# Reducing the PEER product-key candidate set from 256 to 112 pairs, and recovering row and column from the packed position

A Trainium2 kernel in raw Bass, reviewed for correctness before it was run.

## The reference

~~~python
import math
import jax
import jax.numpy as jnp
from jax import lax
import numpy as np
D_MODEL = 1024
BATCH = 1
SEQ = 512
DEPTH = 2
GRID_W = 64
CTX_LEN = 256
NORM_EPS = 1e-6
HEAD_DIM = D_MODEL // 16
GLA_HEADS = 4
GLA_DV = HEAD_DIM
GLA_DK = HEAD_DIM // 2
GLA_GATE_RANK = 16
GLA_TAU = 16.0
GLA_CHUNK = 64
NAT_HEADS = 4
NAT_DH = HEAD_DIM
NAT_WIN_R = 8
NAT_WIN_C = 16
DIFF_HEADS = 4
DIFF_DH = HEAD_DIM
Q_BLOCK = 128
ROPE_BASE = 10000.0
PEER_HEADS = 8
PEER_NKEYS = 128
PEER_EXPERTS = PEER_NKEYS * PEER_NKEYS
PEER_QDIM = 128
PEER_HALF = PEER_QDIM // 2
PEER_TOPK = 16
PEER_TOKEN_BLOCK = 128
GLA_WIDTH = GLA_HEADS * GLA_DV
NAT_WIDTH = NAT_HEADS * NAT_DH
DIFF_WIDTH = DIFF_HEADS * 2 * DIFF_DH
MIX_WIDTH = GLA_WIDTH + NAT_WIDTH + DIFF_WIDTH
PROJ_SIZES = (GLA_HEADS * GLA_DK, GLA_HEADS * GLA_DK, GLA_WIDTH, GLA_WIDTH, GLA_GATE_RANK, GLA_GATE_RANK,
              NAT_WIDTH, NAT_WIDTH, NAT_WIDTH, DIFF_WIDTH, DIFF_WIDTH, DIFF_WIDTH)
PROJ_WIDTH = sum(PROJ_SIZES)
kernel_name = "hybrid_gla_natten_diffattn_peer_dit"
def rms_norm(x, g):
    xf = x.astype(jnp.float32)
    y = xf * lax.rsqrt(jnp.mean(xf * xf, axis=-1, keepdims=True) + NORM_EPS)
    return (y * g.astype(jnp.float32)).astype(x.dtype)
def modulate(x, g, shift, scale):
    return rms_norm(x, g) * (1 + scale) + shift
def heads(t, n):
    return t.reshape(t.shape[:-1] + (n, t.shape[-1] // n))
def flip(t):
    return jnp.flip(t, axis=1)
def split_proj(p):
    points = np.cumsum(PROJ_SIZES)[:-1].tolist()
    return jnp.split(p, points, axis=-1)
def head_rms(o, g):
    of = o.astype(jnp.float32)
    of = of * lax.rsqrt(jnp.mean(of * of, axis=-1, keepdims=True) + NORM_EPS)
    return of.reshape(of.shape[:-2] + (-1,)) * g.astype(jnp.float32)
def gla_scan(q, k, v, g, s0):
    B, L, H, K = q.shape
    V = v.shape[-1]
    n = L // GLA_CHUNK
    def to_chunks(t):
        return t.reshape(B, n, GLA_CHUNK, H, t.shape[-1]).transpose(1, 0, 3, 2, 4).astype(jnp.float32)
    qc, kc, vc, gc = (to_chunks(t) for t in (q, k, v, g))
    mask = jnp.tril(jnp.ones((GLA_CHUNK, GLA_CHUNK), dtype=bool))[:, :, None]
    def step(s, inp):
        qi, ki, vi, gi = inp
        b = jnp.cumsum(gi, axis=2)
        diff = b[:, :, :, None, :] - b[:, :, None, :, :]
        decay = jnp.exp(jnp.where(mask, diff, -jnp.inf))
        a = jnp.einsum('bhik,bhjk,bhijk->bhij', qi, ki, decay)
        o = jnp.einsum('bhij,bhjv->bhiv', a, vi) + jnp.einsum('bhik,bhkv->bhiv', qi * jnp.exp(b), s)
        b_last = b[:, :, -1, :]
        s_new = jnp.exp(b_last)[..., None] * s + jnp.einsum(
            'bhjk,bhjv->bhkv', ki * jnp.exp(b_last[:, :, None, :] - b), vi)
        return s_new, o
    s_fin, o = lax.scan(step, s0.astype(jnp.float32), (qc, kc, vc, gc))
    o = o.transpose(1, 0, 3, 2, 4).reshape(B, L, H, V)
    return o, s_fin
def gla_final_state(k, v, g):
    b = jnp.cumsum(g.astype(jnp.float32), axis=1)
    w = jnp.exp(b[:, -1:] - b)
    return jnp.einsum('blhk,blhv->bhkv', k.astype(jnp.float32) * w, v.astype(jnp.float32))
def gla_inputs(p, gate_up, gate_b):
    q = heads(p[0], GLA_HEADS) * GLA_DK ** -0.5
    k = heads(p[1], GLA_HEADS)
    v = heads(p[2], GLA_HEADS)
    g_f = heads(jax.nn.log_sigmoid((p[4] @ gate_up[0] + gate_b[0]).astype(jnp.float32)) / GLA_TAU, GLA_HEADS)
    g_b = heads(jax.nn.log_sigmoid((p[5] @ gate_up[1] + gate_b[1]).astype(jnp.float32)) / GLA_TAU, GLA_HEADS)
    return q, k, v, g_f, g_b
def gla_output(o, r, norm_g):
    return (head_rms(o, norm_g) * jax.nn.silu(r.astype(jnp.float32))).astype(r.dtype)
def gla_mix(p, pc, gate_up, gate_b, norm_g, need_ctx):
    q, k, v, g_f, g_b = gla_inputs(p, gate_up, gate_b)
    qc, kc, vc, gc_f, gc_b = gla_inputs(pc, gate_up, gate_b)
    s_f = gla_final_state(kc, vc, gc_f)
    s_b = gla_final_state(flip(kc), flip(vc), flip(gc_b))
    o = gla_scan(q, k, v, g_f, s_f)[0] + flip(gla_scan(flip(q), flip(k), flip(v), flip(g_b), s_b)[0])
    y = gla_output(o, p[3], norm_g)
    if not need_ctx:
        return y, None
    zero = jnp.zeros_like(s_f)
    oc = gla_scan(qc, kc, vc, gc_f, zero)[0] + flip(gla_scan(flip(qc), flip(kc), flip(vc), flip(gc_b), zero)[0])
    return y, gla_output(oc, pc[3], norm_g)
def neighbourhood_attention(q, k, v, kc, vc, rpb):
    B, S, H, d = q.shape
    rows = S // GRID_W
    wr = min(NAT_WIN_R, rows)
    r = jnp.arange(rows)
    row_start = jnp.clip(r - wr // 2, 0, rows - wr)
    row_idx = row_start[:, None] + jnp.arange(wr)[None, :]
    cidx = jnp.arange(GRID_W)
    col_start = jnp.clip(cidx - NAT_WIN_C // 2, 0, GRID_W - NAT_WIN_C)
    col_mask = (cidx[None, :] >= col_start[:, None]) & (cidx[None, :] < col_start[:, None] + NAT_WIN_C)
    dr = row_idx - r[:, None] + NAT_WIN_R - 1
    dc = jnp.clip(cidx[None, :] - cidx[:, None] + NAT_WIN_C - 1, 0, 2 * NAT_WIN_C - 2)
    bias = rpb[:, dr[:, None, :, None], dc[None, :, None, :]].astype(jnp.float32)
    scale = d ** -0.5
    qg = q.reshape(B, rows, GRID_W, H, d)
    kg = k.reshape(B, rows, GRID_W, H, d)[:, row_idx]
    vg = v.reshape(B, rows, GRID_W, H, d)[:, row_idx]
    s_win = jnp.einsum('brchd,brjkhd->bhrcjk', qg, kg).astype(jnp.float32) * scale + bias[None]
    s_win = jnp.where(col_mask[:, None, :], s_win, -jnp.inf)
    s_ctx = jnp.einsum('brchd,bmhd->bhrcm', qg, kc).astype(jnp.float32) * scale
    n_win = wr * GRID_W
    s = jnp.concatenate([s_win.reshape(B, H, rows, GRID_W, n_win), s_ctx], axis=-1)
    p = jax.nn.softmax(s, axis=-1).astype(v.dtype)
    p_win = p[..., :n_win].reshape(B, H, rows, GRID_W, wr, GRID_W)
    p_ctx = p[..., n_win:]
    o = jnp.einsum('bhrcjk,brjkhd->brchd', p_win, vg) + jnp.einsum('bhrcm,bmhd->brchd', p_ctx, vc)
    return o.reshape(B, S, H * d)
def softmax_attention(q, k, v):
    s = jnp.einsum('bqhd,bkhd->bhqk', q, k).astype(jnp.float32) * q.shape[-1] ** -0.5
    p = jax.nn.softmax(s, axis=-1).astype(v.dtype)
    return jnp.einsum('bhqk,bkhd->bqhd', p, v)
def rope_1d(x, pos):
    half = x.shape[-1] // 2
    inv = ROPE_BASE ** (-jnp.arange(half, dtype=jnp.float32) / half)
    ang = pos.astype(jnp.float32)[:, None] * inv[None, :]
    cos = jnp.cos(ang)[None, :, None, :]
    sin = jnp.sin(ang)[None, :, None, :]
    x1 = x[..., :half].astype(jnp.float32)
    x2 = x[..., half:].astype(jnp.float32)
    return jnp.concatenate([x1 * cos - x2 * sin, x2 * cos + x1 * sin], axis=-1).astype(x.dtype)
def rope_axial(x, row, col):
    h = x.shape[-1] // 2
    return jnp.concatenate([rope_1d(x[..., :h], row), rope_1d(x[..., h:], col)], axis=-1)
def diff_inputs(p):
    q = p[9].reshape(p[9].shape[:-1] + (DIFF_HEADS, 2, DIFF_DH))
    k = p[10].reshape(p[10].shape[:-1] + (DIFF_HEADS, 2, DIFF_DH))
    v = heads(p[11], DIFF_HEADS)
    return q[..., 0, :], q[..., 1, :], k[..., 0, :], k[..., 1, :], v
def diff_core(q1, q2, k1, k2, v, lam):
    scale = q1.shape[-1] ** -0.5
    a1 = jax.nn.softmax(jnp.einsum('bqhd,bkhd->bhqk', q1, k1).astype(jnp.float32) * scale, axis=-1)
    a2 = jax.nn.softmax(jnp.einsum('bqhd,bkhd->bhqk', q2, k2).astype(jnp.float32) * scale, axis=-1)
    return jnp.einsum('bhqk,bkhe->bqhe', (a1 - lam * a2).astype(v.dtype), v)
def diff_attention_latent(q1, q2, k1, k2, v, k1c, k2c, vc, lam):
    B, S, H, d = q1.shape
    k1a = jnp.concatenate([k1c, k1], axis=1)
    k2a = jnp.concatenate([k2c, k2], axis=1)
    va = jnp.concatenate([vc, v], axis=1)
    nb = S // Q_BLOCK
    def to_blocks(t):
        return jnp.swapaxes(t.reshape(B, nb, Q_BLOCK, H, d), 0, 1)
    def attend(qs):
        return diff_core(qs[0], qs[1], k1a, k2a, va, lam)
    o = lax.map(attend, (to_blocks(q1), to_blocks(q2)))
    return jnp.swapaxes(o, 0, 1).reshape(B, S, H, 2 * d)
def token_mix(h, hc, row, col, w_in, gate_up, gate_b, gla_g, rpb, lam_vec, diff_g, lam_init, need_ctx):
    p = split_proj(h @ w_in)
    pc = split_proj(hc @ w_in)
    y_gla, yc_gla = gla_mix(p, pc, gate_up, gate_b, gla_g, need_ctx)
    nq, nk, nv = (heads(t, NAT_HEADS) for t in p[6:9])
    nqc, nkc, nvc = (heads(t, NAT_HEADS) for t in pc[6:9])
    y_nat = neighbourhood_attention(nq, nk, nv, nkc, nvc, rpb)
    lv = lam_vec.astype(jnp.float32)
    lam = jnp.exp(jnp.sum(lv[0] * lv[1])) - jnp.exp(jnp.sum(lv[2] * lv[3])) + lam_init
    q1, q2, k1, k2, dv = diff_inputs(p)
    q1c, q2c, k1c, k2c, dvc = diff_inputs(pc)
    q1, q2, k1, k2 = (rope_axial(t, row, col) for t in (q1, q2, k1, k2))
    o_diff = diff_attention_latent(q1, q2, k1, k2, dv, k1c, k2c, dvc, lam)
    y_diff = head_rms(o_diff, diff_g) * (1.0 - lam_init)
    y = jnp.concatenate([y_gla, y_nat.astype(h.dtype), y_diff.astype(h.dtype)], axis=-1)
    if not need_ctx:
        return y, None
    yc_nat = softmax_attention(nqc, nkc, nvc).reshape(hc.shape[:-1] + (NAT_WIDTH,))
    yc_diff = head_rms(diff_core(q1c, q2c, k1c, k2c, dvc, lam), diff_g) * (1.0 - lam_init)
    yc = jnp.concatenate([yc_gla, yc_nat.astype(hc.dtype), yc_diff.astype(hc.dtype)], axis=-1)
    return y, yc
def peer_ffn(h, wq, subkeys, u, v):
    B, L, D = h.shape
    hb = h.reshape(-1, PEER_TOKEN_BLOCK, D)
    def block(hx):
        tb = hx.shape[0]
        q = (hx @ wq).reshape(tb, PEER_HEADS, 2, PEER_HALF)
        s1 = jnp.einsum('thd,nd->thn', q[:, :, 0], subkeys[0]).astype(jnp.float32)
        s2 = jnp.einsum('thd,nd->thn', q[:, :, 1], subkeys[1]).astype(jnp.float32)
        v1, i1 = lax.top_k(s1, PEER_TOPK)
        v2, i2 = lax.top_k(s2, PEER_TOPK)
        cand = (v1[..., :, None] + v2[..., None, :]).reshape(tb, PEER_HEADS, -1)
        cid = (i1[..., :, None] * PEER_NKEYS + i2[..., None, :]).reshape(tb, PEER_HEADS, -1)
        top, pos = lax.top_k(cand, PEER_TOPK)
        eid = jnp.take_along_axis(cid, pos, axis=-1)
        gate = jax.nn.softmax(top, axis=-1)
        act = jax.nn.gelu(jnp.einsum('td,thkd->thk', hx, u[eid]).astype(jnp.float32))
        return jnp.einsum('thk,thkd->td', (gate * act).astype(hx.dtype), v[eid])
    return lax.map(block, hb).reshape(B, L, D)
def setup_inputs(seed: int = 0) -> dict:
    key = jax.random.key(seed)
    ks = jax.random.split(key, 21)
    D = D_MODEL
    def nrm(k, shape, s):
        return jax.random.normal(k, shape, jnp.float32) * s
    return {
        "x": nrm(ks[0], (BATCH, SEQ, D), 1.0),
        "c": nrm(ks[1], (BATCH, D), 1.0),
        "ctx": nrm(ks[2], (BATCH, CTX_LEN, D), 1.0),
        "c_ctx": nrm(ks[3], (D,), 1.0),
        "ada_w": nrm(ks[4], (DEPTH, D, 6 * D), 0.5 * D ** -0.5),
        "ada_b": nrm(ks[5], (DEPTH, 6 * D), 0.01),
        "norm1_g": 1.0 + nrm(ks[6], (DEPTH, D), 0.02),
        "norm2_g": 1.0 + nrm(ks[7], (DEPTH, D), 0.02),
        "w_in": nrm(ks[8], (DEPTH, D, PROJ_WIDTH), D ** -0.5),
        "gla_gate_up": nrm(ks[9], (DEPTH, 2, GLA_GATE_RANK, GLA_HEADS * GLA_DK), GLA_GATE_RANK ** -0.5),
        "gla_gate_b": 1.0 + nrm(ks[10], (DEPTH, 2, GLA_HEADS * GLA_DK), 0.1),
        "gla_norm_g": 1.0 + nrm(ks[11], (DEPTH, GLA_WIDTH), 0.02),
        "nat_rpb": nrm(ks[12], (DEPTH, NAT_HEADS, 2 * NAT_WIN_R - 1, 2 * NAT_WIN_C - 1), 0.1),
        "diff_lambda": nrm(ks[13], (DEPTH, 4, DIFF_DH), 0.1),
        "diff_norm_g": 1.0 + nrm(ks[14], (DEPTH, DIFF_WIDTH), 0.02),
        "w_out": nrm(ks[15], (DEPTH, MIX_WIDTH, D), MIX_WIDTH ** -0.5),
        "peer_wq": nrm(ks[16], (DEPTH, D, PEER_HEADS * PEER_QDIM), D ** -0.5),
        "peer_subkeys": nrm(ks[17], (DEPTH, 2, PEER_NKEYS, PEER_HALF), PEER_HALF ** -0.5),
        "peer_u": nrm(ks[18], (DEPTH, PEER_EXPERTS, D), D ** -0.5),
        "peer_v": nrm(ks[19], (DEPTH, PEER_EXPERTS, D), PEER_HEADS ** -0.5),
        "final_g": 1.0 + nrm(ks[20], (D,), 0.02),
    }
def reference(x, c, ctx, c_ctx, ada_w, ada_b, norm1_g, norm2_g, w_in, gla_gate_up, gla_gate_b, gla_norm_g,
              nat_rpb, diff_lambda, diff_norm_g, w_out, peer_wq, peer_subkeys, peer_u, peer_v, final_g):
    B, S, D = x.shape
    t = jnp.arange(S)
    row = t // GRID_W
    col = t % GRID_W
    xc = ctx
    for l in range(DEPTH):
        last = l == DEPTH - 1
        lam_init = 0.8 - 0.6 * math.exp(-0.3 * l)
        mod = jnp.split((jax.nn.silu(c) @ ada_w[l] + ada_b[l])[:, None, :], 6, axis=-1)
        mod_c = jnp.split(jax.nn.silu(c_ctx) @ ada_w[l] + ada_b[l], 6, axis=-1)
        h = modulate(x, norm1_g[l], mod[0], mod[1])
        hc = modulate(xc, norm1_g[l], mod_c[0], mod_c[1])
        y, yc = token_mix(h, hc, row, col, w_in[l], gla_gate_up[l], gla_gate_b[l], gla_norm_g[l],
                          nat_rpb[l], diff_lambda[l], diff_norm_g[l], lam_init, not last)
        x = x + mod[2] * (y @ w_out[l])
        h2 = modulate(x, norm2_g[l], mod[3], mod[4])
        x = x + mod[5] * peer_ffn(h2, peer_wq[l], peer_subkeys[l], peer_u[l], peer_v[l])
        if not last:
            xc = xc + mod_c[2] * (yc @ w_out[l])
            hc2 = modulate(xc, norm2_g[l], mod_c[3], mod_c[4])
            xc = xc + mod_c[5] * peer_ffn(hc2, peer_wq[l], peer_subkeys[l], peer_u[l], peer_v[l])
    return rms_norm(x, final_g)
_drawn_inputs = setup_inputs
def setup_inputs(seed=0):
    import zlib
    import numpy as np
    out = dict(_drawn_inputs(seed))
    spreads = {}
    factors = {'ada_b': 3.184,
     'norm1_g': 5.821,
     'norm2_g': 15.387,
     'gla_gate_b': 5.074,
     'gla_norm_g': 8.0,
     'nat_rpb': 8.0,
     'diff_lambda': 5.866,
     'diff_norm_g': 37.867,
     'final_g': 8.747}
    for name, (base, spread) in spreads.items():
        noise = np.random.default_rng([zlib.crc32(name.encode()), seed]).standard_normal(out[name].shape)
        drawn = base * np.exp(spread * noise) if base else spread * noise
        out[name] = jnp.asarray(drawn.astype(out[name].dtype))
    for name, factor in factors.items():
        out[name] = (out[name] * factor).astype(out[name].dtype)
    return out
~~~

## The kernel before

This version passed the check below.

Parts that the change does not touch are left out, as marked.

~~~python
from contextlib import ExitStack
from math import exp as _exp
import numpy as np
import concourse.bass as bass
from concourse import mybir
ALU = mybir.AluOpType
ACT = mybir.ActivationFunctionType
F32 = mybir.dt.float32
U8 = mybir.dt.uint8
U32 = mybir.dt.uint32
AX_X = mybir.AxisListType.X
P = 128
D = 1024
KD = D // P
DEPTH = 2
HIDDEN = 4
SEQ, CTX = 512, 256
CT, LT = CTX // P, SEQ // P
NT = CT + LT
TOK = NT * P
GRID_W = 64
EPS = 1e-6
GQ, GK, GV, GR, GG = 0, 128, 256, 512, 768
NQ, NK, NV = 800, 1056, 1312
DQ, DK, DV = 1568, 2080, 2592
PROJ = 3104
HEADS = 4
PROJ_CHUNKS = [(GQ, 512, True), (GR, 288, True), (NQ, 256, False), (NK, 512, True),
               (DQ, 512, False), (DK, 512, True), (DV, 512, True)]
LEVELS = [64, 32, 16, 8, 4, 2, 1]
NLEV = len(LEVELS) + 1
TAU = 16.0
PH, TOPK, NKEYS = 8, 16, 128
SLOTS = PH * TOPK
EXPERTS = NKEYS * NKEYS
ADA_PART = 2048
PROJ_RING = 2
RING = 8
NEG = -3.0e38
def lam_init(l):
    return 0.8 - 0.6 * _exp(-0.3 * l)
def shape_constants():
    t = np.arange(SEQ)
    inv = np.float32(10000.0) ** (-np.arange(16, dtype=np.float32) / np.float32(16))
    rope = np.zeros((SEQ, 2, 2, 2, 16), np.float32)
    for a, pos in enumerate((t // GRID_W, t % GRID_W)):
        ang = pos.astype(np.float32)[:, None] * inv[None, :].astype(np.float32)
        rope[:, 0, a, 0] = rope[:, 0, a, 1] = np.cos(ang)
        rope[:, 1, a, 0] = -np.sin(ang)
        rope[:, 1, a, 1] = np.sin(ang)
    j, i = np.arange(P)[:, None], np.arange(P)[None, :]
    levels = np.zeros((P, 2, NLEV, P), np.float32)
    for n, s in enumerate(LEVELS):
        same = j // (2 * s) == i // (2 * s)
        levels[:, 0, n] = same & (j // s % 2 == 0) & (i // s % 2 == 1)
        levels[:, 1, n] = same & (j // s % 2 == 1) & (i // s % 2 == 0)
    levels[:, :, NLEV - 1] = (i == j)[:, None]
    block = (np.arange(P)[:, None] // 32 == np.arange(256)[None, :] // 64).astype(np.float32)
    q, k = np.arange(P)[:, None] % GRID_W, np.arange(GRID_W)[None, :]
    start = np.clip(q - 8, 0, GRID_W - 16)
    window = np.where((k >= start) & (k < start + 16), 0.0, -1.0e30).astype(np.float32)
    iota = np.broadcast_to(np.arange(16, dtype=np.float32), (P, 16))
    return {
        "rope": rope.reshape(SEQ, 128), "levels": levels.reshape(P, 2 * NLEV * P),
        "small": np.concatenate([np.eye(P, dtype=np.float32), block, window, iota], axis=1),
    }
class Stage:
    def __init__(self, nc, name):
        self.nc, self.name, self.sems, self.gathers, self.stack = nc, name, [], [], ExitStack()
    def sem(self, name):
        s = self.stack.enter_context(self.nc.semaphore(f"{self.name}_{name}"))
        self.sems.append(s)
        return s
    def sb(self, name, shape, dt=F32):
        return self.stack.enter_context(self.nc.sbuf_tensor(f"{self.name}_{name}", shape, dt))
    def ps(self, name, shape):
        return self.stack.enter_context(self.nc.psum_tensor(f"{self.name}_{name}", shape, F32))
    def __enter__(self):
        return self
    def __exit__(self, *e):
        if e[0] is None:
            with self.nc.Block() as block:
                @block.sync
# ... lines 84 to 105 left out
class Chain:
    def __init__(self, eng, sem):
        self.eng, self.sem, self.count = eng, sem, 0
    def mark(self, ins):
        self.count += 1
        ins.then_inc(self.sem, 1)
        return self.count
    def hold(self, at):
        self.eng.wait_ge(self.sem, at)
    def __call__(self, ins):
        self.hold(self.mark(ins))
def load(eng, dst, src, sem):
    eng.dma_start(dst, src).then_inc(sem, 16)
# ... lines 119 to 122 left out
def ada_strips(nc, m, acc, w, k):
# ... lines 124 to 126 left out
    return mm
def ada_bias(eng, m, rows, part, sem):
    for strip in range(4):
        b = m.ada_b[0:1, ADA_PART * part + 512 * strip:ADA_PART * part + 512 * strip + 512]
        eng.dma_start(rows[32 * strip:32 * strip + 2], bass.AP(b.tensor, b.offset, [[0, 2], [1, 512]])).then_inc(sem, 16)
def ada_store(eng, m, rows, part, sem):
    for strip in range(4):
        at = ADA_PART * part + 512 * strip
        eng.dma_start(m.mods[0][:, at:at + 512], rows[32 * strip:32 * strip + 2]).then_inc(sem, 16)
def setup(nc, m, PR, HT, first_w, scratch):
    with Stage(nc, "setup") as st:
# ... lines 138 to 153 left out
        with nc.Block() as block:
# ... lines 155 to 168 left out
            def _(act):
# ... lines 170 to 176 left out
                act.wait_ge(m.rpb_in, 16)
                act.dma_start(m.rpb_pad, bcast(m.pad[:], 1, GRID_W)).then_inc(m.rpb_in, 16)
                for t in range(NT):
                    if t == 0:
# ... lines 181 to 210 left out
            def _(dve):
# ... lines 212 to 215 left out
                for strip in range(4):
                    for stream in range(2):
                        one = m.small[32 * strip:32 * strip + 2, 32 * strip + 1 - stream:32 * strip + 2 - stream]
                        nc.vector.tensor_copy(pick[32 * strip:32 * strip + 2, stream], stretch(one, P)).then_inc(picked, 1)
                dve.wait_ge(biases, 64)
                dve.wait_ge(used, KD)
# ... lines 222 to 229 left out
def mod_row(m, l, ctx, which):
    return m.mods[l].rearrange("s (w d) -> s w d", w=6)[ctx, which]
def norm_modulate(nc, m, l, gain, which, t0, t1, HT, st, block, ht, rows_of, H=None, after=None, ready=False):
    sc, sh, g, junk = rows_of[:, 0:2], rows_of[:, 2:4], rows_of[:, 4], rows_of[:, 5]
    stat = st.sb("stat", [P, 4, NT])
    own = H is None
    h = st.sb("h", [P, 2, D]) if own else H
    tr = st.ps("htr", [P, 2, 2, 512])
# ... lines 238 to 302 left out
    def _(pe):
        for i, t in enumerate(tiles):
# ... lines 305 to 311 left out
            mm.then_inc(trs, 1)
            if after is not None:
                after(pe, i)
def project(nc, m, l, HT, PR, w, scratch):
    last = l == DEPTH - 1
    first = l == 0
    WR, BANKS, AR = PROJ_RING, 3, 2
    t1 = NT - HIDDEN if last else NT
    EARLY = min(t1 - 1, BANKS)
    TABLES_AT = [[], [], [0, 1], [2, 3], [4, 5], [6], [7]]
    ADA_FROM, ADA_STEP, PARTS = NT + 2, 2, (1, 2)
    with Stage(nc, f"proj{l}") as st:
# ... lines 324 to 326 left out
        ht = st.sem("ht0"), st.sem("ht1")
        if first:
            ada, rows = st.sb("ada", [P, AR, ADA_PART]), st.sb("rows", [P, len(PARTS), 512])
            mod = st.ps("mod", [P, 512])
# ... lines 331 to 333 left out
            table_in, table_out, windowed = (st.sem(x) for x in ("tablein", "tableout", "windowed"))
        chunks = [x for x in PROJ_CHUNKS if x[2] or not last or t1 > CT]
        work = [(c, t) for c in range(len(chunks)) for t in range(t1) if chunks[c][2] or not last or t >= CT]
        kept = st.sem("kept")
        with nc.Block() as block:
            def product(pe, i):
# ... lines 340 to 344 left out
                if i == 0 or work[i - 1][0] != c:
                    if first and c < WR:
                        pe.wait_ge(m.first_w[c], 16)
                    else:
                        pe.wait_ge(ws[c % WR], 16 * (c // WR + (0 if first else 1)))
                if i >= BANKS:
                    pe.wait_ge(ev, i - BANKS + 1)
# ... lines 352 to 355 left out
            def early(pe, i):
                if 0 < i <= EARLY:
                    product(pe, i - 1)
            norm_modulate(nc, m, l, m.a["norm1_g"][l], 0, 0, t1, HT, st, block, ht, scratch, after=early, ready=first)
            def window_table(sp, n):
                if n == 0:
# ... lines 362 to 371 left out
            def _(sp):
                for c, (c0, wd, _) in enumerate(chunks):
                    if first and c < WR:
                        continue
                    if c >= WR:
                        sp.wait_ge(prods, sum(x[0] <= c - WR for x in work))
                    sp.dma_start(w[:, c % WR, :, 0:wd], m.w_in[l].rearrange("(k p) n -> p k n", p=P)[
                        :, :, c0:c0 + wd]).then_inc(ws[c % WR], 16)
                    if first:
                        for n in TABLES_AT[c]:
                            window_table(sp, n)
                if first:
                    sp.wait_ge(table_out, 16 * DEPTH * HEADS)
            @block.gpsimd
            def _(pool):
                if not first:
                    return
                for n in range(DEPTH * HEADS):
                    pool.wait_ge(table_in, 32 * (n + 1))
                    nc.gpsimd.tensor_tensor(table, table, bcast(m.window, 1, 14), ALU.add).then_inc(windowed, 1)
            ADA_N = len(PARTS) * KD if first else 0
            def ada_step(i):
# ... lines 394 to 405 left out
            def _(act):
                if not first:
                    for t in range(t1, NT):
                        act.dma_start(PR[:, t], m.pr[(t - t1) * P:(t - t1 + 1) * P]).then_inc(kept, 16)
                    act.wait_ge(kept, 16 * HIDDEN)
                    return
                for p, part in enumerate(PARTS):
                    ada_bias(act, m, rows[:, p], part, biases)
                for n in range(ADA_N):
                    if n >= AR:
                        act.wait_ge(used, n - AR + 1)
                    k, at = n % KD, ADA_PART * PARTS[n // KD]
                    act.dma_start(ada[:, n % AR], m.ada_w[0, k * P:(k + 1) * P, at:at + ADA_PART]).then_inc(adas[n % AR], 16)
                for p, part in enumerate(PARTS):
                    act.wait_ge(added, 4 * (p + 1))
                    ada_store(act, m, rows[:, p], part, stored)
# ... lines 422 to 437 left out
SMALL = P + 256 + GRID_W + 16
_INS = ["x", "c", "ctx", "c_ctx", "ada_w", "ada_b", "norm1_g", "norm2_g", "w_in", "gla_gate_up", "gla_gate_b",
        "gla_norm_g", "nat_rpb", "diff_lambda", "diff_norm_g", "w_out", "peer_wq", "peer_subkeys", "peer_u",
        "peer_v", "final_g"]
def build(nc, a, out, stop=None, keep=None):
# ... lines 443 to 448 left out
    m.mods = nc.dram_tensor("mods", (DEPTH, 2, 6 * D), F32, kind="Internal").ap()
    m.rpb_pad = nc.dram_tensor("rpb_pad", (DEPTH * HEADS * 15, GRID_W, P), F32, kind="Internal").ap()
    with ExitStack() as ctx:
        def sb(name, shape, dt=F32):
            return ctx.enter_context(nc.sbuf_tensor(name, shape, dt))
        m.pr = nc.dram_tensor("kept", (HIDDEN * P, PROJ), F32, kind="Internal").ap()
        m.bias = nc.dram_tensor("window_bias", (DEPTH, HEADS, P, 14 * GRID_W), F32, kind="Internal").ap()
# ... lines 456 to 461 left out
        m.rpb_in = ctx.enter_context(nc.semaphore("rpb_in"))
# ... lines 463 to 466 left out
        m.ug = [ctx.enter_context(nc.semaphore(f"u_rows{i}")) for i in range(RING)]
        m.vg = [ctx.enter_context(nc.semaphore(f"v_rows{i}")) for i in range(RING)]
        m.first_w = [ctx.enter_context(nc.semaphore(f"first_w{i}")) for i in range(PROJ_RING)]
# ... lines 470 to 473 left out
def layer(nc, m, l, stop, out):
    t0 = CT if l == DEPTH - 1 else 0
    with nc.sbuf_tensor(f"Y{l}", [P, NT, D], F32) as Y:
        with nc.sbuf_tensor(f"PR{l}", [P, NT, PROJ], F32) as PR:
            with nc.sbuf_tensor(f"HT{l}", [P, KD, TOK], F32) as HT, nc.sbuf_tensor(f"W{l}", [P, PROJ_RING, KD, 512], F32) as w:
# ... lines 479 to 492 left out
        experts(nc, m, l, t0, Y, out)
def bcast(ap, at, n):
    dims = [list(x) for x in ap.ap]
    return bass.AP(ap.tensor, ap.offset, dims[:at] + [[0, n]] + dims[at:])
def stretch(ap, n):
    dims = [list(x) for x in ap.ap]
    assert dims[-1][1] == 1
    return bass.AP(ap.tensor, ap.offset, dims[:-1] + [[0, n]])
def gla(nc, m, l, PR, Y):
# ... lines 502 to 504 left out
    with ExitStack() as ctx:
        def sb(name, shape):
            return ctx.enter_context(nc.sbuf_tensor(f"gla{l}_{name}", shape, F32))
        QT, KT = sb("QT", [P, TOK]), sb("KT", [P, TOK])
        B = sb("B", [P, 2, NT, P + 1])
        QW = sb("QW", [P, 2, TOK])
        S = sb("S", [P, 2, NT, 256])
        gla_gates(nc, m, l, PR, QT, KT, B, QW, S, orders)
        gla_scores(nc, m, l, t0, PR, Y, QT, KT, B, QW, S, orders)
def gla_gates(nc, m, l, PR, QT, KT, B, QW, S, orders):
    with Stage(nc, f"gates{l}") as st:
        up, brow, bcol = st.sb("up", [16, 2, P]), st.sb("brow", [2, P]), st.sb("bcol", [P, 2])
        GT = st.sb("GT", [16, 2, TOK])
        a, e, g = st.sb("a", [P, 2, TOK]), st.sb("e", [P, 2, TOK]), st.sb("g", [P, 2, TOK])
        ones, tot = st.sb("ones", [P, P]), st.sb("tot", [P, 2, NT])
        KW, KN = st.sb("KW", [P, 2, TOK]), st.sb("KN", [P, 2, NT, P])
        U = st.sb("U", [P, 2, 256])
        tr = st.ps("tr", [P, 2, 512])
        Z = st.ps("Z", [P, 2, 1024])
# ... lines 524 to 530 left out
        with nc.Block() as block:
# ... lines 532 to 572 left out
            def _(act):
# ... lines 574 to 586 left out
                for d in range(2):
                    act.wait_ge(args, d + 1)
                    first, second = B[:, d, :, 1 - d:P + 1 - d], a[:, d].rearrange("p (t s) -> p t s", s=P)
                    e3, g3 = (x[:, d].rearrange("p (t s) -> p t s", s=P) for x in (e, g))
                    nc.scalar.activation(e3, first, ACT.Exp, scale=1.0 / TAU).then_inc(expw, 1)
                    nc.scalar.activation(g3, second, ACT.Exp, scale=1.0 / TAU).then_inc(expw, 1)
                    nc.scalar.activation(tot[:, d], B[:, d, :, P], ACT.Exp, scale=1.0 / TAU).then_inc(expd, 1)
# ... lines 594 to 597 left out
            def _(dve):
# ... lines 599 to 604 left out
                for t in range(NT):
                    dve.wait_ge(trs, t + 1)
                    nc.vector.tensor_scalar(QT[:, t * P:(t + 1) * P], tr[:, t % 2, 0:P], 32 ** -0.5, None, ALU.mult).then_inc(evq, 1)
                    nc.vector.tensor_copy(GT[:, :, t * P:(t + 1) * P], tr[0:16, t % 2, 2 * P:4 * P].rearrange(
                        "p (d n) -> p d n", d=2)).then_inc(evg, 1)
                dve.wait_ge(bready, 1)
                for d in range(2):
                    dve.wait_ge(zs, d + 1)
                    nc.vector.tensor_scalar(g[:, d], Z[:, d, 0:TOK], bcol[:, d:d + 1], None, ALU.add).then_inc(zbs, 1)
                for d in range(2):
                    dve.wait_ge(lns, d + 1)
# ... lines 616 to 641 left out
def gla_scores(nc, m, l, t0, PR, Y, QT, KT, B, QW, S, orders):
    tiles = [(d, t) for d in range(2) for t in range(t0, NT)]
    n_dir = NT - t0
    BANKS = 6
    OPERANDS_AT, EVACUATE_AT = 1, 3
    with Stage(nc, f"glascore{l}") as st:
        masks = st.sb("masks", [P, 2, NLEV, P], U8)
        K = st.sb("K", [P, 3, NLEV - 1, P])
        QF = st.sb("QF", [P, NLEV - 1, P])
        Q = st.sb("Q", [P, 2, NLEV, HEADS, P])
        A = st.sb("A", [P, 2, HEADS, P])
        levels = A[:].rearrange("p b h i -> p (b h) i")
        sc = st.ps("sc", [P, BANKS, 512])
        O = st.ps("O", [P, 2, 512])
# ... lines 656 to 659 left out
        with nc.Block() as block:
# ... lines 661 to 667 left out
            def _(act):
                def decay(n):
                    F = K[:, n % 3]
# ... lines 671 to 674 left out
                def expand(n):
# ... lines 676 to 683 left out
                    for h, rows in enumerate(head_rows):
                        ins = nc.scalar.activation(Q[rows, n % 2, 0:NLEV - 1, h], QF[rows], ACT.Copy)
                    ins.then_inc(qexp, 1)
                decay(0)
                decay(1)
# ... lines 689 to 736 left out
            def _(dve):
                link = Chain(dve, chain)
                def difference(n, lv):
# ... lines 740 to 745 left out
                    nc.vector.tensor_tensor(K[:, n % 3, lv].rearrange("p (n s) -> p n s", s=2 * s),
                                            b, stretch(border, 2 * s), ALU.subtract).then_inc(subs, 1)
                def operands(n):
                    t = tiles[n][1]
                    dve.wait_ge(decays, n + 1)
                    if n:
                        dve.wait_ge(qexp, n)
                    nc.vector.tensor_tensor(QF[:], K[:, n % 3], bcast(QT[:, t * P:(t + 1) * P], 1, NLEV - 1),
                                            ALU.mult).then_inc(qf, 1)
                def evacuate(n):
# ... lines 756 to 769 left out
                for n, (d, t) in enumerate(tiles):
# ... lines 771 to 774 left out
                    for lv in range(NLEV):
# ... lines 776 to 778 left out
                        if lv < NLEV - 1:
                            s = LEVELS[lv]
                            into = level_half(into, s, 1 - d).rearrange("p (h n) s -> p h n s", h=HEADS)
                            mask = bcast(level_half(masks[:, d, lv], s, 1 - d), 1, HEADS)
                            src = sc[:, k % BANKS, 0:256].rearrange("p (h n s) -> p h n s", h=HEADS, s=s)
                        else:
                            into = A[:, n % 2]
                            mask = bcast(masks[:, d, lv], 1, HEADS)
                            src = sc[:, k % BANKS].rearrange("p (h i) -> p h i", h=HEADS)
                        if lv:
# ... lines 789 to 802 left out
def attention(nc, m, l, PR, Y, kind):
    diff = kind == "diff"
    maps = 2 if diff else 1
    last = l == DEPTH - 1
    CQ = 4 if diff else 2
    q0, k0, v0 = (DQ, DK, DV) if diff else (NQ, NK, NV)
    dv = 128 if diff else 64
    y0 = 512 if diff else 256
    tq = CT if last else 0
    units = [(t, h) for t in range(tq, NT) for h in range(HEADS)]
    keys = [TOK if t >= CT else CTX for t, _ in units]
    wide = [int(n == TOK) for n in keys]
    N = len(units)
    first_wide = wide.index(1)
    with Stage(nc, f"{kind}{l}") as st:
        QT, KT = st.sb("QT", [P, CQ, 2, TOK]), st.sb("KT", [P, CQ, TOK])
        E = st.sb("E", [P, 2, maps, TOK])
        AT = st.sb("AT", [P, 2, TOK])
        stat = st.sb("stat", [P, 3, 16])
        S = st.ps("S", [P, 2, 1024])
        tr = st.ps("tr", [P, 2, 512])
        O = st.ps("O", [P, 2, 512])
# ... lines 825 to 834 left out
        else:
            bias = st.sb("bias", [P, HEADS, 14, GRID_W])
            SB = st.sb("SB", [P, 2, SEQ])
            rope = st.sb("rope", [P, LT, P])
            r1, r2 = st.sb("r1", [P, 512]), st.sb("r2", [P, 512])
            G_STEPS = range(first_wide + 2, first_wide + 16, 2)
            SILU_AT, ROOT_AT = 1, G_STEPS[4]
# ... lines 842 to 847 left out
        with nc.Block() as block:
# ... lines 849 to 859 left out
            def _(pool):
# ... lines 861 to 868 left out
                for t in range(CT, NT):
                    cos = bcast(rope[:, t - CT, 0:64], 1, 8)
                    sin = rope[:, t - CT, 64:128].rearrange("p (a h f) -> p a h f", a=2, h=2)
                    for c0 in (DQ, DK):
# ... lines 873 to 875 left out
                        for half in range(2):
                            src = x.rearrange("p (g a h f) -> p g a h f", g=8, a=2, h=2)[:, :, :, 1 - half]
                            dst = r2[:].rearrange("p (g a h f) -> p g a h f", g=8, a=2, h=2)[:, :, :, half]
                            ins = nc.gpsimd.tensor_tensor(dst, src, bcast(sin[:, :, half], 1, 8), ALU.mult)
                        link(ins)
                        link(nc.gpsimd.tensor_tensor(x, r1[:], r2[:], ALU.add))
            @block.tensor
# ... lines 883 to 934 left out
            def _(act):
                for t in range(NT):
# ... lines 937 to 940 left out
                    for half in range(2):
                        rows = slice(64 * half, 64 * half + 64)
                        ins = nc.scalar.activation(QT[rows, :, half, t * P:(t + 1) * P],
                                                   S[rows, t % 2, 0:CQ * P].rearrange("p (c n) -> p c n", n=P),
                                                   ACT.Copy, scale=64 ** -0.5)
                    ins.then_inc(evq, 1)
                if diff:
                    act.wait_ge(lams, 1)
# ... lines 949 to 995 left out
            def _(dve):
# ... lines 997 to 1001 left out
                if diff:
# ... lines 1003 to 1008 left out
                    link(nc.vector.tensor_tensor(lamv[:, 4:5], lamv[:, 3:4], lamv[:, 2:3], ALU.subtract))
                    link(nc.vector.tensor_scalar(lamv[:, 5:6], lamv[:, 4:5], lam_init(l), None, ALU.subtract))
                def maxima(u):
                    t, h = units[u]
                    s, r, nk = u % 2, u % 3, keys[u]
                    for j in range(maps):
                        g = maps * u + j
                        dve.wait_ge(scores, g + 1)
                        if diff or not wide[u]:
                            nc.vector.tensor_reduce(stat[:, r, j:j + 1], S[:, g % 2, 0:nk], AX_X, ALU.max, negate=True).then_inc(negs, 1)
                            continue
                        link(nc.vector.tensor_reduce(stat[:, r, 2:3], S[:, g % 2, 0:CTX], AX_X, ALU.max))
                        if u < first_wide + HEADS:
                            dve.wait_ge(biases[h], 16)
                        first = 6 - 2 * (t - CT)
                        link(nc.vector.tensor_tensor_reduce(
                            out=SB[:, s], in0=S[:, g % 2, CTX:TOK], in1=bias[:, h, first:first + 8].rearrange("p r c -> p (r c)"),
                            scale=1.0, scalar=stat[:, r, 2:3], op0=ALU.add, op1=ALU.max, accum_out=stat[:, r, 3:4]))
                        nc.vector.tensor_scalar(stat[:, r, 0:1], stat[:, r, 3:4], -1.0, None, ALU.mult).then_inc(negs, 1)
                def combine(u):
                    s, r, nk = u % 2, u % 3, keys[u]
# ... lines 1030 to 1043 left out
                def final(u):
                    t, h = units[u]
                    dve.wait_ge(outs, u + 1)
                    nc.vector.tensor_scalar(Y[:, t, y0 + h * dv:y0 + (h + 1) * dv], O[:, u % 2, 0:dv], stat[:, u % 3, 8:9],
                                            None, ALU.mult).then_inc(oev, 1)
                done = None if diff else Chain(dve, g_chain)
                def gla_output(step):
                    o, n = Y[:, tq:NT, 0:256], n_out * HEADS
# ... lines 1052 to 1058 left out
                    elif step == 3:
                        dve.wait_ge(g_gains, 16)
                        done(nc.vector.tensor_tensor(o, o, bcast(g_gain[:], 1, n_out), ALU.mult))
                    elif step == 4:
                        dve.wait_ge(g_silus, 1)
# ... lines 1064 to 1067 left out
                    else:
                        for i in range(n_out):
                            oh = Y[:, tq + i, 0:256].rearrange("p (h v) -> p h v", v=64)
                            nc.vector.tensor_tensor(oh, oh, stretch(g_stat[:, 3, i * HEADS:(i + 1) * HEADS].rearrange(
                                "p (h o) -> p h o", o=1), 64), ALU.mult)
                maxima(0)
# ... lines 1074 to 1082 left out
                        if u >= 2:
                            dve.wait_ge(outs, u - 1)
                        nc.vector.tensor_copy(AT[:, u % 2, 512:TOK], tr[:, 1, 0:256]).then_inc(evb, 1)
                    if not diff and u >= 2:
                        final(u - 2)
                    if not diff and u in G_STEPS:
                        gla_output(G_STEPS.index(u))
                if not diff:
                    final(N - 2)
                    final(N - 1)
def key_place(ps, n, half):
    return ps[:, half, n % 2 * NKEYS:(n % 2 + 1) * NKEYS]
def key_scores(nc, pe, s, sems, ps, step, queries):
    if step:
        pe.wait_ge(sems.searched, 2 * step)
    for n in range(2 * step, 2 * step + 2):
        h = n % PH
        for half in range(2):
            rows = slice(64 * half, 64 * half + 64)
            mm = nc.tensor.matmul(key_place(ps, n, half), queries[rows, h],
                                  s.sub[rows], start=True, stop=True)
    mm.then_inc(sems.keyed, 1)
def search(nc, dve, link, s, sems, ps, n):
    h = n % PH
    dve.wait_ge(sems.keyed, n // 2 + 1)
    val, idx = s.val[:, :, h], s.idx[:, :, h]
    score = [key_place(ps, n, half) for half in range(2)]
    for half in range(2):
        ins = nc.vector.max(val[:, half, 0:8], score[half])
    at = link.mark(ins)
    yield
    link.hold(at)
    for half in range(2):
        nc.vector.max_index(idx[:, half, 0:8], val[:, half, 0:8], score[half])
        ins = nc.vector.match_replace(s.rest[:, half], val[:, half, 0:8], score[half], NEG)
    ins.then_inc(sems.searched, 1)
    yield
    dve.wait_ge(sems.searched, n + 1)
    for half in range(2):
        ins = nc.vector.max(val[:, half, 8:16], s.rest[:, half])
    at = link.mark(ins)
    yield
    link.hold(at)
    for half in range(2):
        nc.vector.max_index(idx[:, half, 8:16], val[:, half, 8:16], s.rest[:, half])
    cand = s.cand[:].rearrange("p (i j) -> p i j", j=TOPK)
    at = link.mark(nc.vector.tensor_tensor(cand, stretch(val[:, 0].rearrange("p (i o) -> p i o", o=1), TOPK),
                                           bcast(val[:, 1], 1, TOPK), ALU.add))
    yield
    link.hold(at)
    top, pos, rest = s.top[:, h], s.pos[:, h], s.rest[:].rearrange("p a b -> p (a b)")
    at = link.mark(nc.vector.max(top[:, 0:8], s.cand[:]))
    yield
    link.hold(at)
    nc.vector.max_index(pos[:, 0:8], top[:, 0:8], s.cand[:])
    at = link.mark(nc.vector.match_replace(rest, top[:, 0:8], s.cand[:], NEG))
    yield
    link.hold(at)
    at = link.mark(nc.vector.max(top[:, 8:16], rest))
    yield
    link.hold(at)
    at = link.mark(nc.vector.max_index(pos[:, 8:16], top[:, 8:16], rest))
    yield
    link.hold(at)
def select(nc, dve, link, s, sems, l, j, place):
    largest = s.top[:, :, 0:1]
    nc.vector.tensor_tensor(s.soft[:].rearrange("p (h k) -> p h k", k=TOPK), s.top[:], stretch(largest, TOPK),
                            ALU.subtract).then_inc(sems.shifted, 1)
    pos = s.pos[:].rearrange("p h k -> p (h k)")
    nc.vector.tensor_scalar(s.part[:, 0], pos, 4, None, ALU.logical_shift_right)
    at = link.mark(nc.vector.tensor_scalar(s.part[:, 1], pos, 15, None, ALU.bitwise_and))
    yield
    link.hold(at)
    nc.vector.tensor_copy(s.idxf[:], s.idx[:])
    at = link.mark(nc.vector.tensor_copy(s.partf[:], s.part[:]))
    yield
    HH = PH // 2
    for a in range(0, PH, HH):
        heads = slice(a * TOPK, (a + HH) * TOPK)
        for half in range(2):
            link.hold(at)
            at = link.mark(nc.vector.tensor_tensor(s.hot[:], stretch(s.partf[:, half, heads].rearrange("p (n o) -> p n o", o=1), TOPK),
                                                   bcast(s.iota, 1, HH * TOPK), ALU.is_equal))
            yield
            link.hold(at)
            hot = s.hot[:].rearrange("p (h k) j -> p h k j", h=HH)
            at = link.mark(nc.vector.tensor_tensor(hot, hot, bcast(s.idxf[:, half, a:a + HH], 2, TOPK), ALU.mult))
            yield
            link.hold(at)
            at = link.mark(nc.vector.tensor_reduce(s.sel[:, half, heads], s.hot[:], AX_X, ALU.add))
            yield
        link.hold(at)
        at = link.mark(nc.vector.scalar_tensor_tensor(out=s.sel[:, 2, heads], in0=s.sel[:, 0, heads], scalar=float(NKEYS),
                                                      in1=s.sel[:, 1, heads], op0=ALU.mult, op1=ALU.add))
        yield
        link.hold(at)
        at = link.mark(nc.vector.tensor_scalar(s.chosen[:, place, heads], s.sel[:, 2, heads], float(l * EXPERTS), None, ALU.add))
        yield
        link.hold(at)
        nc.vector.tensor_copy(s.expert[:, place, heads], s.chosen[:, place, heads]).then_inc(sems.chosen, 1)
    dve.wait_ge(sems.soft, j + 1)
    soft = s.soft[:].rearrange("p (h k) -> p h k", k=TOPK)
    at = link.mark(nc.vector.tensor_reduce(s.sums[:, 0], soft, AX_X, ALU.add))
    yield
    link.hold(at)
    at = link.mark(nc.vector.reciprocal(s.sums[:, 1], s.sums[:, 0]))
    yield
    link.hold(at)
    nc.vector.tensor_tensor(s.gate[:, place].rearrange("p (h k) -> p h k", k=TOPK), soft,
                            stretch(s.sums[:, 1].rearrange("p (h o) -> p h o", o=1), TOPK), ALU.mult).then_inc(sems.gated, 1)
def retrieve(nc, dve, link, s, sems, ps, l, j, place):
    for h in range(PH):
        yield from search(nc, dve, link, s, sems, ps, PH * j + h)
    yield from select(nc, dve, link, s, sems, l, j, place)
def softmax_exp(nc, act, s, sems, j):
    act.wait_ge(sems.shifted, j + 1)
    nc.scalar.activation(s.soft[:], s.soft[:], ACT.Exp).then_inc(sems.soft, 1)
def search_sems(st):
    sems = Model()
    sems.queries, sems.keyed, sems.searched, sems.shifted, sems.soft, sems.chosen, sems.gated, sems.chain = (
        st.sem(x) for x in ("queries", "keyed", "searched", "shifted", "soft", "chosen", "gated", "chain"))
    return sems
def experts(nc, m, l, t0, Y, out):
    tiles = list(range(NT - HIDDEN, NT)) + list(range(CT, NT - HIDDEN)) + list(range(t0, CT))
    T = len(tiles)
    n_heads = T * HEADS
    rstat = m.rstat
    GROUPS, GROUP = 32, 4
    RGROUPS = RING // GROUP
    u_rows, v_rows = (m.a[n].rearrange("l e d -> (l e) d") for n in ("peer_u", "peer_v"))
    more = l + 1 < DEPTH
    CW = 256
    CHUNKS = 6 * D // CW
    MOD_AT, MOD_ADD = [4, 10, 16, 22], [56, 104]
    STEP_AT, SIDE_AT = [0, 4, 8, 12], 8
    QUERIES_AT = [1, 5, 9, 13]
    EXPERTS_AT, WEIGHTS_AT, WTR_AT = 9, 2, 1
    LAG = RING
    OUT_AT, TURNED_AT = 28, 48
    AHEAD_AT = [76 + 4 * n for n in range(RING)]
    U_ALL, V_ALL = T * SLOTS, T * SLOTS
    FIRST_V = SLOTS + LAG
    TAIL = U_ALL - FIRST_V
    streams = [0, 1] if t0 < CT else [0]
    norm_streams = [0, 1] if t0 < CT else [1]
    with Stage(nc, f"experts{l}") as st:
# ... lines 1229 to 1237 left out
        HT = lent[:].rearrange("p (k n) -> p k n", n=TOK)
# ... lines 1239 to 1246 left out
        stat = st.sb("stat", [P, 3, NT])
        s.val, s.idx = st.sb("val", [P, 2, PH, TOPK]), st.sb("idx", [P, 2, PH, TOPK], U32)
        s.top, s.pos = st.sb("top", [P, PH, TOPK]), st.sb("pos", [P, PH, TOPK], U32)
        s.rest, s.cand = st.sb("rest", [P, 2, NKEYS]), st.sb("cand", [P, 256])
        sub_rows = s.cand[:, 0:NKEYS].rearrange("n (s d) -> n s d", s=2)
        s.idxf, s.part, s.partf = st.sb("idxf", [P, 2, PH, TOPK]), st.sb("part", [P, 2, SLOTS], U32), st.sb("partf", [P, 2, SLOTS])
        s.hot, s.sel = st.sb("hot", [P, SLOTS // 2, TOPK]), st.sb("sel", [P, 3, SLOTS])
        s.soft, s.sums = st.sb("soft", [P, SLOTS]), st.sb("sums", [P, 2, PH])
        s.chosen, s.expert, s.gate = st.sb("chosen", [P, 2, SLOTS]), st.sb("expert", [P, 2, SLOTS], U32), st.sb("gate", [P, 2, SLOTS])
# ... lines 1256 to 1295 left out
        WIDTHS = [240] * 12 + [PROJ - 12 * 240]
        ROWS_AT = 4 * (T - 1)
        units = [(c, i) for c in range(2) for i in range(HIDDEN - 1)] + [(c, HIDDEN - 1) for c in range(2)]
        units += [(c, i) for c in range(2, len(WIDTHS)) for i in range(HIDDEN)]
        EARLY_UNITS = 2 * (HIDDEN - 1)
        last_unit = {c: max(u for u, x in enumerate(units) if x[0] == c) for c in range(len(WIDTHS))}
        UNITS_AT = [11, 11, 12, 12, 13, 13] + [g for g in range(15, 32) for _ in range(2)]
        UNITS_AT = [(T - 1) * GROUPS + g for g in UNITS_AT]
        UNITS_AT += [T * GROUPS + 2 + 2 * n for n in range(len(units) - len(UNITS_AT))]
        BEFORE = sum(g < T * GROUPS for g in UNITS_AT)
        TURN_AT = [(T - 1) * GROUPS + g for g in (8, 9, 11, 14)]
        MEAN_AT, SHIFT_AT, COEF_AT = [24, 30, 36, 46], [27, 33, 39, 49], 6
        CLOSE_AT = [OUT_AT + 12, OUT_AT + 16]
# ... lines 1309 to 1322 left out
        with nc.Block() as block:
            @block.gpsimd
            def _(pool):
                pool.wait_ge(prods, 2 * T)
                for n in range(FIRST_V + V_ALL):
                    j, k = n // SLOTS, n % SLOTS
                    if n < U_ALL:
                        if k in (0, SLOTS // 2):
                            pool.wait_ge(sems.chosen, 2 * j + 1 + 2 * k // SLOTS)
                        if n >= RING:
                            pool.wait_ge(dots, n - RING + 1)
                        pool.indirect_dma_start(s.U[:, n % RING], None, u_rows, bass.IndirectOffsetOnAxis(
                            ap=s.expert[:, j % 2, k:k + 1], axis=0)).then_inc(ug[n % RING], 16)
                    v = AHEAD_AT.index(n) if n in AHEAD_AT else n - FIRST_V
                    if v >= RING or n in AHEAD_AT:
# ... lines 1338 to 1349 left out
                        into, done, _ = v_slot(v)
                        pool.indirect_dma_start(into, None, v_rows, bass.IndirectOffsetOnAxis(
                            ap=s.turned[:, i % 2, e:e + 1], axis=0)).then_inc(done, 16)
                for v in range(V_ALL - 2 * RING, V_ALL):
# ... lines 1354 to 1405 left out
            def _(act):
# ... lines 1407 to 1469 left out
                zero = m.iota[:, 0:1]
                nc.scalar.activation(s.spread, stretch(zero, P * 32), ACT.Copy).then_inc(zeroed, 1)
                for j in range(T + 1):
                    if j:
# ... lines 1474 to 1480 left out
                        for c in range(GROUP):
                            into = bass.AP(s.spread.tensor, s.spread.offset + c * 32 * 32, [[KD * TOK, P], [33, 32]])
                            ins = nc.scalar.activation(into, tr[:, P + 32 * c:P + 32 * c + 32], ACT.Copy)
                        ins.then_inc(spread, 1)
                    for i in [j - 2] if 2 <= j < T else [T - 2, T - 1] if j == T else []:
                        if not more:
# ... lines 1487 to 1512 left out
            def _(pe):
# ... lines 1514 to 1562 left out
                pe.wait_ge(key_in, 16)
                nc.tensor.transpose(ps[:, 0, 0:NKEYS], s.cand[:, 0:NKEYS], m.ident).then_inc(ytrs, 1)
                transposes("y", 1)
                project_out(0, 0)
# ... lines 1567 to 1617 left out
                for G in range((FIRST_V + V_ALL) // GROUP):
# ... lines 1619 to 1643 left out
                    V = G - FIRST_V // GROUP
# ... lines 1645 to 1668 left out
            def _(dve):
                link = Chain(dve, sems.chain)
                def norm_heads(i):
                    t = tiles[i]
                    for h in range(HEADS):
                        o = Y[:, t, 512 + h * 128:640 + h * 128]
                        u = (t - t0) * HEADS + h
                        ins = nc.vector.scalar_tensor_tensor(out=o, in0=o, scalar=rstat[:, 3, u:u + 1],
                                                             in1=gain[:, h * 128:(h + 1) * 128], op0=ALU.mult, op1=ALU.mult)
                    ins.then_inc(normed, 1)
                def evacuate(kind, i):
                    dve.wait_ge(turns, place[kind, i] + 1)
# ... lines 1681 to 1762 left out
                def next_norm(k):
# ... lines 1764 to 1771 left out
                    elif k in SHIFT_AT:
# ... lines 1773 to 1782 left out
                        nc.vector.tensor_tensor(next_h, next_h, next_sh, ALU.add).then_inc(next_hs, 1)
                def close(i, part):
                    if part == 0:
                        dve.wait_ge(next_sq, i + 1)
# ... lines 1787 to 1827 left out
def kernel(**inputs):
# ... lines 1829 to 1834 left out
    for name, a in list(inputs.items()) + list(shape_constants().items()):
        a = _np.ascontiguousarray(a)
        arrays[f"in_{name}_dram"] = a
        args[name] = nc.dram_tensor(f"in_{name}_dram", a.shape, _mybir.dt.from_np(a.dtype), kind="ExternalInput").ap()
    out = nc.dram_tensor("out_dram", (1, SEQ, D), F32, kind="ExternalOutput").ap()
# ... lines 1840 to 1843 left out
~~~

## The change

Each PEER head adds two descending top-16 lists and takes the 16 best sums. A pair whose row and column are both at least 4 is dominated by at least 24 other pairs, so only rows 0–3 at full width and rows 4–15 at width 4 are kept. This packs 112 candidates, so the second-stage `max`, `max_index` and `match_replace` scan fewer than half as many elements. `select` then decodes the packed position into row and column with a position-dependent mask and a maximum of two shifts.

~~~diff
--- before.py
+++ after.py
@@ -31,8 +31,10 @@
 NLEV = len(LEVELS) + 1
 TAU = 16.0
 PH, TOPK, NKEYS = 8, 16, 128
 SLOTS = PH * TOPK
+WIDE = 4
+PAIRS = WIDE * TOPK + (TOPK - WIDE) * WIDE
 EXPERTS = NKEYS * NKEYS
 ADA_PART = 2048
 PROJ_RING = 2
 RING = 8
@@ -1124,19 +1126,23 @@
     yield
     link.hold(at)
     for half in range(2):
         nc.vector.max_index(idx[:, half, 8:16], val[:, half, 8:16], s.rest[:, half])
-    cand = s.cand[:].rearrange("p (i j) -> p i j", j=TOPK)
-    at = link.mark(nc.vector.tensor_tensor(cand, stretch(val[:, 0].rearrange("p (i o) -> p i o", o=1), TOPK),
-                                           bcast(val[:, 1], 1, TOPK), ALU.add))
+    cand = s.cand[:, 0:PAIRS]
+    for first, last, width, at in ((0, WIDE, TOPK, 0), (WIDE, TOPK, WIDE, WIDE * TOPK)):
+        rows = last - first
+        ins = nc.vector.tensor_tensor(cand[:, at:at + rows * width].rearrange("p (i j) -> p i j", j=width),
+                                      stretch(val[:, 0, first:last].rearrange("p (i o) -> p i o", o=1), width),
+                                      bcast(val[:, 1, 0:width], 1, rows), ALU.add)
+    at = link.mark(ins)
     yield
     link.hold(at)
-    top, pos, rest = s.top[:, h], s.pos[:, h], s.rest[:].rearrange("p a b -> p (a b)")
-    at = link.mark(nc.vector.max(top[:, 0:8], s.cand[:]))
+    top, pos, rest = s.top[:, h], s.pos[:, h], s.rest[:].rearrange("p a b -> p (a b)")[:, 0:PAIRS]
+    at = link.mark(nc.vector.max(top[:, 0:8], cand))
     yield
     link.hold(at)
-    nc.vector.max_index(pos[:, 0:8], top[:, 0:8], s.cand[:])
-    at = link.mark(nc.vector.match_replace(rest, top[:, 0:8], s.cand[:], NEG))
+    nc.vector.max_index(pos[:, 0:8], top[:, 0:8], cand)
+    at = link.mark(nc.vector.match_replace(rest, top[:, 0:8], cand, NEG))
     yield
     link.hold(at)
     at = link.mark(nc.vector.max(top[:, 8:16], rest))
     yield
@@ -1149,13 +1155,30 @@
     nc.vector.tensor_tensor(s.soft[:].rearrange("p (h k) -> p h k", k=TOPK), s.top[:], stretch(largest, TOPK),
                             ALU.subtract).then_inc(sems.shifted, 1)
     pos = s.pos[:].rearrange("p h k -> p (h k)")
     nc.vector.tensor_scalar(s.part[:, 0], pos, 4, None, ALU.logical_shift_right)
-    at = link.mark(nc.vector.tensor_scalar(s.part[:, 1], pos, 15, None, ALU.bitwise_and))
+    at = link.mark(nc.vector.tensor_copy(s.partf[:, 1], pos))
     yield
     link.hold(at)
+    at = link.mark(nc.vector.tensor_scalar(s.partf[:, 0], s.partf[:, 1], float(WIDE * TOPK), float(WIDE - TOPK), ALU.is_ge, ALU.mult))
+    yield
+    link.hold(at)
+    at = link.mark(nc.vector.tensor_scalar(s.part[:, 1], s.partf[:, 0], float(TOPK - 1), None, ALU.add))
+    yield
+    link.hold(at)
+    at = link.mark(nc.vector.tensor_tensor(s.part[:, 1], pos, s.part[:, 1], ALU.bitwise_and))
     nc.vector.tensor_copy(s.idxf[:], s.idx[:])
-    at = link.mark(nc.vector.tensor_copy(s.partf[:], s.part[:]))
+    yield
+    link.hold(at)
+    nc.vector.tensor_copy(s.partf[:], s.part[:])
+    at = link.mark(nc.vector.tensor_scalar(s.part[:, 1], pos, 2, None, ALU.logical_shift_right))
+    yield
+    link.hold(at)
+    at = link.mark(nc.vector.tensor_copy(s.sel[:, 2], s.part[:, 1]))
+    yield
+    link.hold(at)
+    at = link.mark(nc.vector.scalar_tensor_tensor(out=s.partf[:, 0], in0=s.sel[:, 2], scalar=float(WIDE - TOPK), in1=s.partf[:, 0],
+                                                  op0=ALU.add, op1=ALU.max))
     yield
     HH = PH // 2
     for a in range(0, PH, HH):
         heads = slice(a * TOPK, (a + HH) * TOPK)
~~~

## The check

The check is the build for the chip, then a run in the instruction-level simulator with its race detector on. The run must end, and the outputs must be finite and agree with the reference within bounds. The ways it can end:

A. it passes
B. a data race: two accesses to the same memory (SBUF, PSUM or DRAM) that nothing orders, a PSUM bank conflict among them
C. a semaphore race: a wait that different increments can meet, or an increment or clear that is not ordered with a wait and can change what the wait sees
D. deadlock or hang: instructions wait on each other for ever, whether the build finds the cycle, the simulator stops, or the run times out
E. NaN or inf turns up in an output or on the way
F. wrong values: finite, but they differ from the reference by more than the check allows
G. a read of memory that was never written or still holds another tile's data, or an access out of bounds
H. the build refuses the kernel: no space, an operand or instruction that the hardware rules do not allow, or a check of the builder such as low-precision accumulation
I. the chip stops the program with an error

## The review, before the run

**Candidate set.** `PAIRS` is 4·16 + 12·4 = 112. A dropped pair has i ≥ 4 and j ≥ 4, so at least 5·5 − 1 = 24 pairs have a sum no smaller and an earlier flat index. It cannot be in the top 16, even with ties. Packing keeps lexicographic order, so ties resolve as before.

**Building `cand`.**
- The loop writes columns 0:64 as (4, 16) and 64:112 as (12, 4). Both `stretch` and `bcast` give matching shapes.
- The loop variable `at` shadows the chain count, but the old count has already been held and `at = link.mark(ins)` rebinds it.
- Only the second add is marked. Older code does the same for the two `max` calls of a half-pair, so the mark covers both adds.
- `rest` is cut to 0:112 for both its writer and its readers, so no stale column is scanned.
- `sub_rows` borrows `s.cand[:, 0:NKEYS]` only for the key load and transpose. The new writes are a subset of the old ones.

**Decode, columns.** `partf[:,0]` becomes 0 or −12 from `is_ge` 64, and adding 15 gives mask 15 or 3 in U32. `pos & 15` is right below 64. `pos & 3` is right above, since 64 is a multiple of 4. All values are small and exact in fp32.

**Decode, rows.** The result is `max((pos>>2) − 12, pos>>4)`.
- pos 63 gives max(3, 3) = 3.
- pos 48 gives max(0, 3) = 3.
- pos 64 gives max(4, 4) = 4.
- pos 111 gives max(15, 6) = 15.
- With q = pos>>2, q>>2 ≥ q − 12 for q ≤ 15, and the reverse holds for q ≥ 16.

The full `tensor_copy(s.partf[:], s.part[:])` overwrites the flag in `partf[:,0]`. By then the flag has been consumed, and `pos>>4` is what the final max needs.

**Ordering on VectorE.**
- Each new read of a fresh value follows a `link.hold(at)`: `partf[:,1]` before `is_ge`, `partf[:,0]` before +15, the mask before the AND, the AND before the copy, `part[:,1]` before the copy to `sel[:,2]`, and `sel[:,2]` before the final op.
- `idxf` is copied after the AND's mark, so the next hold does not cover it. Later marks do, before the first multiply by `s.idxf`.
- `sel[:, 2]` as scratch is safe. Its old readers were held in the previous tile, and its next writer comes after the final op has been held.

**Least trusted place.** `tensor_copy(s.partf[:], s.part[:])` reads `part[:,1]`, and the next instruction, `tensor_scalar(s.part[:, 1], pos, 2, ...)`, overwrites it with no wait between. This is a write after a read on one in-order engine. The VectorE page of the Trainium skill documents stale same-engine reads after writes, and its PSUM page describes ScalarE and VectorE queues as strict FIFO. An earlier read is not expected to see a later write. Only an overly strict detector would object.

**Schedule.** `retrieve` had 8·8 + 20 = 84 yields and now has 8·8 + 25 = 89. The driver is in omitted lines. `STEP_AT` (a key step every 4 groups of 4 slots, two heads of 8 yields each) fits one step per slot. On that reading the work ends near slot 89 of 128. `chosen` still rises twice per tile. The pool needs it for the next tile's first gather, at most `RING` = 8 slots ahead of the dots. `shifted` still rises first in `select`, so ACT's exponential is not delayed, and `soft` and `gated` counts are unchanged.

**Build rules.** `max` gets 112 elements. The bitwise AND has U32 on every operand. An fp32 add writing U32 converts on output, as the existing copy into `s.expert` does. All operands start at partition 0.

Chances: A 80, B 9, C 1, D 2, E 0.5, F 3, G 1, H 3, I 0.5.

Forecast: A

## The result

The version failed with a data race.

~~~text
RaceCondition: Single-core race (core 0)
WRITE(experts0_part) without proper synchronization with prior op READ(experts0_part) which is DVE instruction #884, but this WRITE is only synchronized with DVE instructions through #882.
Prior Instruction I-15309 : DVE TensorCopy wait:S[experts0_chain]>=74 out=[dt.float32@experts0_partf_set:[[256, 128], [1, 256]]] in=[dt.uint32@experts0_part_set:[[256, 128], [1, 256]]] 
Current Instruction I-15310 : DVE TensorScalarPtr out=[dt.uint32@experts0_part_set+128:[[256, 128], [1, 128]]] in=[dt.uint32@experts0_pos_set:[[128, 128], [1, 128]], 2] op0=AluOpType.logical_shift_right reverse0=False op1=AluOpType.bypass reverse1=False apply_transpose=False is_tensor_scalar_addr=False is_scalar_tensor_tensor=False is_tensor_tensor_scan=False negate_second_output=False  update:S[experts0_chain]++1
~~~

## The repair

A later version passed the same check. Against the failing version:

~~~diff
--- before.py
+++ after.py
@@ -1164,22 +1164,22 @@
     link.hold(at)
     at = link.mark(nc.vector.tensor_scalar(s.part[:, 1], s.partf[:, 0], float(TOPK - 1), None, ALU.add))
     yield
     link.hold(at)
     at = link.mark(nc.vector.tensor_tensor(s.part[:, 1], pos, s.part[:, 1], ALU.bitwise_and))
     nc.vector.tensor_copy(s.idxf[:], s.idx[:])
     yield
     link.hold(at)
     nc.vector.tensor_copy(s.partf[:], s.part[:])
-    at = link.mark(nc.vector.tensor_scalar(s.part[:, 1], pos, 2, None, ALU.logical_shift_right))
+    at = link.mark(nc.vector.tensor_scalar(pos, pos, 2, None, ALU.logical_shift_right))
     yield
     link.hold(at)
-    at = link.mark(nc.vector.tensor_copy(s.sel[:, 2], s.part[:, 1]))
+    at = link.mark(nc.vector.tensor_copy(s.sel[:, 2], pos))
     yield
     link.hold(at)
     at = link.mark(nc.vector.scalar_tensor_tensor(out=s.partf[:, 0], in0=s.sel[:, 2], scalar=float(WIDE - TOPK), in1=s.partf[:, 0],
                                                   op0=ALU.add, op1=ALU.max))
     yield
     HH = PH // 2
     for a in range(0, PH, HH):
         heads = slice(a * TOPK, (a + HH) * TOPK)
         for half in range(2):
~~~

## Why

The race is a write after a read inside `select`, on the scratch buffer `s.part`. The failing version has these two lines back to back:

`nc.vector.tensor_copy(s.partf[:], s.part[:])`
`at = link.mark(nc.vector.tensor_scalar(s.part[:, 1], pos, 2, None, ALU.logical_shift_right))`

The copy reads both halves of `s.part`. In the message its input is 256 uint32 elements per partition. The shift then writes 128 elements starting at offset 128, which is the half `s.part[:, 1]` that the copy has just been reading. The copy carries no `link.mark`, and no `link.hold` stands between the two.

The last wait before the pair is the `link.hold(at)` in front of the copy. Its `at` is the mark of `nc.vector.tensor_tensor(s.part[:, 1], pos, s.part[:, 1], ALU.bitwise_and)`. The message shows that wait on the copy as `wait:S[experts0_chain]>=74`.

In code order the AND is followed by `nc.vector.tensor_copy(s.idxf[:], s.idx[:])` and then by the copy into `s.partf`. This fits the tool's numbers: the write is ordered through #882 (the AND), one instruction lies between (the `idxf` copy), and the unordered read is #884. The lines that drive the generator are left out, so the numbering of the middle instruction is inferred. The two racing instructions are printed in the message itself.

The checker does not take issue order between two compute instructions on VectorE as ordering. In its account a wait on a compute instruction's increment orders what follows it behind that engine's compute instructions up to the one that made the increment, and not behind later ones. The word "through" in the message shows that reach.

The version before the change had no such pair. There `s.part` was written twice, copied once under a mark, and not written again within the tile. The change reused `s.part[:, 1]` for a second shift after that copy.

The repair moves the second shift to another destination:

`at = link.mark(nc.vector.tensor_scalar(pos, pos, 2, None, ALU.logical_shift_right))`

`s.part` is then not written after the copy within the tile. The new destination `pos` was read by the `>> 4` shift, by the copy into `s.partf[:, 1]` and by the AND. All three come no later than the AND's mark, which the existing `link.hold(at)` covers. The shift's own read of `pos` belongs to the same instruction.

Nothing shown in `select` needs the unshifted `pos` afterwards. `search` writes all 16 positions of every head again through `max_index`. So the repair removes the unordered pair rather than hiding it, and it adds neither a wait nor a step.

The change to `nc.vector.tensor_copy(s.sel[:, 2], pos)` only follows the value to its new home. The copy into `s.partf` is still unmarked, but the shift behind it is marked. The later holds therefore cover that copy before `scalar_tensor_tensor` reads `s.partf[:, 0]`.

The 112-pair candidate set, the mask arithmetic and the row recovery by maximum are untouched by the repair. The repaired version passed the same check, so their values are within bounds. A mark on the copy with a hold before the shift would also order the pair, at the price of one more wait (not run).

## On a chip

Nothing shown demonstrates harm on a chip. The VectorE page of the Trainium skill measures stale data for a same-engine read after a write with no semaphore, and reports no case of a later write overtaking an earlier read. The same page says that an instruction that is not held may start before the previous one has finished, so the pages shown settle neither safety nor harm for this pair.

## The review in hindsight

The review found the exact pair, named it the least trusted place, and still chose A with B at 9. The statement "This is a write after a read on one in-order engine" is true. The step that went wrong is the conclusion drawn from it, "Only an overly strict detector would object." The check does object, and the review did not test against the unchanged code its assumption that issue order is accepted.

Its ordering section tested that "Each new read of a fresh value follows a `link.hold(at)`", which is the read-after-write half of the rule. It checked the earlier readers of `sel[:, 2]` too, but for `s.part[:, 1]` it saw that no wait stood between and excused it.

The unchanged code of `select` shows the other half. From `half` 0 to `half` 1, `link.hold(at)` waits for the `tensor_reduce` that reads `s.hot` before the next `is_equal` writes `s.hot`. That `is_equal` needs nothing the reduce produced. For that `is_equal` the hold serves a write after a read on VectorE, and the new pair had no counterpart.

The review's account of the candidate set, the mask and the row decode was right, as the repaired run bears out.

## What to carry to other kernels

When a change reuses a scratch buffer within one engine's sequence, list the earlier readers of each new write as well as the earlier writers of each new read. In a kernel with hand-placed semaphores, for a read and a later write by two VectorE instructions the race detector needs the last reader covered by a wait, such as one whose increment comes from the last reader or from a later compute instruction on that engine, or by an explicit drain; program order did not satisfy it here. An unmarked instruction placed after the last mark is not covered by a hold on that mark. Writing to a buffer whose readers are already held can fix the pair without another wait, if nothing later needs that buffer's old contents.
